# A change to a kernel

A Trainium2 kernel in Tile. Each change is traced through the code before it is run; then its result is given, and at the end why.

## The inputs

From the reference program:

~~~python
D_MODEL = 1024
BATCH = 1
SEQ = 256
DEPTH = 2
N_A_LAYERS = DEPTH // 2
N_B_LAYERS = DEPTH - N_A_LAYERS
CONV_WIDTH = 31
FOX_HEADS = 16
FOX_HEAD_DIM = D_MODEL // FOX_HEADS
MEM_LEN = 256
MEM_HEADS = 4
MEM_HEAD_DIM = D_MODEL // MEM_HEADS
D_FF = 4 * D_MODEL
Q_BLOCK = 128
RMS_EPS = 1e-6
LN_EPS = 1e-5
DEPTH_2 = 1
GLA_HEADS = 4
GLA_DK = D_MODEL // 16
GLA_DV = D_MODEL // 8
GLA_LOWRANK = 16
GLA_TAU = 16.0
GLA_CHUNK = 64
MOBA_HEADS = 4
MOBA_DH = 128
MOBA_BLOCK = 256
MOBA_TOPK = 3
MOBA_QCHUNK = 32
NUM_BUCKETS = 32
MAX_DISTANCE = 128
MAX_EXACT = NUM_BUCKETS // 2
D_FF_2 = 2816
FFN_RES = 0.5
EPS = 1e-6
N_MOD = 9
GLA_QK_W = GLA_HEADS * GLA_DK
GLA_V_W = GLA_HEADS * GLA_DV
MOBA_W = MOBA_HEADS * MOBA_DH
IN_SIZES = (GLA_QK_W, GLA_QK_W, GLA_V_W, GLA_LOWRANK, GLA_V_W, MOBA_W, MOBA_W, MOBA_W, D_MODEL, D_MODEL)
IN_WIDTH = sum(IN_SIZES)
_drawn_inputs = setup_inputs
def setup_inputs(seed=0):
    out = dict(first_inputs(seed))
    for name, value in second_inputs(seed + 1).items():
        if name != "x":
            out[name + "_2"] = value
    return out
def setup_inputs(seed=0):
    import zlib
    import numpy as np
    out = dict(_drawn_inputs(seed))
    spreads = {}
    factors = {'norm_mix_g': 2.958,
     'norm_mem_g': 8.0,
     'norm_memsrc_g': 8.0,
     'conv_pw1_b': 7.222,
     'conv_dw_b': 3.766,
     'conv_ln_g': 2.925,
     'conv_ln_b': 8.0,
     'kv_norm_g': 5.936,
     'b_ada_2': 6.522,
     'norm_ff1_2': 7.2,
     'norm_mix_2': 4.668,
     'b_gla_lr_2': 8.0,
     'gla_norm_2': 8.0,
     'rel_bias_2': 4.323,
     'norm_ff2_2': 7.532}
    for name, (base, spread) in spreads.items():
        noise = np.random.default_rng([zlib.crc32(name.encode()), seed]).standard_normal(out[name].shape)
        drawn = base * np.exp(spread * noise) if base else spread * noise
        out[name] = __import__('jax').numpy.asarray(drawn.astype(out[name].dtype))
    for name, factor in factors.items():
        out[name] = (out[name] * factor).astype(out[name].dtype)
    return out
~~~

## The kernel

This version passes the check below. Parts that the changes do not touch are left out, as marked.

~~~python
import math
from contextlib import ExitStack
import numpy as np
import concourse.bass as bass
import concourse.tile as tile
from concourse import mybir
F32 = mybir.dt.float32
F32R = mybir.dt.float32r
BF16 = mybir.dt.bfloat16
U8 = mybir.dt.uint8
AF = mybir.ActivationFunctionType
ALU = mybir.AluOpType
AX = mybir.AxisListType
PSUM = bass.MemoryType.PSUM
P = 128
S = 256
D = 1024
# ... lines 18 to 23 left out
ADA = 9
# ... lines 25 to 36 left out
def plan():
    L = []
    def ws(tag, w, l, cols):
# ... lines 40 to 195 left out
def consts():
    i = np.arange(P)
    ident = np.eye(P, dtype=np.float32)
# ... lines 199 to 230 left out
class Stream:
# ... lines 232 to 255 left out
    def _hs(self):
        kind, n = self.items[self.ph]
        if kind == "w":
            t = self.k.whp.tile([P, 2048], F32R, tag="wh", name="wh")
            self.k.nc.scalar.activation(t, self.raw[self.ph], AF.Copy)
            self.h[n] = t
        self.ph += 1
    def _ls(self):
        kind, n = self.items[self.pl]
        r = self.raw.pop(self.pl)
        if kind == "w":
            t = self.k.wlp.tile([P, 2048], F32R, tag="wl", name="wl")
            e = self.k.nc.gpsimd if self.pool_l[0] <= n < self.pool_l[1] else self.k.nc.vector
            e.tensor_tensor(t, r, self.h[n].bitcast(F32), op=ALU.subtract)
# ... lines 270 to 273 left out
    def pump(self, c, ha, la):
        def upto(x):
            return self.pos[min(x, self.n - 1)] + 1
        while self.ph < upto(c + ha):
            while self.pd <= self.ph:
                while self.pd >= self.pl + RAWB:
# ... lines 280 to 282 left out
        while self.pl < upto(c + la):
            self._ls()
        while self.pd < min(len(self.items), self.pl + RAWB):
            self._dma()
    def next(self, tag, ha=None, la=None):
        c = self.cur
        assert BIG[c][1] == tag, (BIG[c], tag)
# ... lines 290 to 296 stand in the diff
        self.stop, self.done = stop, False
    def vec(self, n, j=None):
        o, w = VEC[n]
        return self.vecs[:, o:o + w] if j is None else self.vecs[:, o + j:o + j + 1]
    def mm3(self, ps, terms):
        n = len(terms)
        for t, (lh, ll, rh, rl) in enumerate(terms):
            self.nc.tensor.matmul(ps, lh, rh, start=(t == 0), stop=False)
            self.nc.tensor.matmul(ps, lh, rl, start=False, stop=False)
            self.nc.tensor.matmul(ps, ll, rh, start=False, stop=(t == n - 1))
# ... lines 307 to 317 stand in the diff
                ps = self.psp.tile([P, 2, S], F32, tag="ps", name="ps")
                res.append(ps)
            self.mm3(ps[:, n % 2, :], [(wh[:, n, k], wl[:, n, k], h[:, k, :], l[:, k, :])
                                       for k in range(nk)])
        return res[0] if nt == 2 else res
    def new_acc(self):
        return [[self.accp.tile([P, 512], F32, tag="acc", name="acc") for _ in range(2)]
                for _ in range(2)]
    def as_mm(self, acc, T, half, wh, wl, j, h, l, first, last):
        nc = self.nc
        o = slice(half * 512, half * 512 + 512)
        ts = slice(T * P, T * P + P)
        nc.tensor.matmul(acc[T][half], h[:, ts], wh[:, j, o], start=first, stop=False)
        nc.tensor.matmul(acc[T][half], h[:, ts], wl[:, j, o], start=False, stop=False)
        nc.tensor.matmul(acc[T][half], l[:, ts], wh[:, j, o], start=False, stop=last)
    def as_full(self, acc, tag, hl2, first, last=False):
        wh, wl = self.S.next(tag)
        wh = wh.rearrange("p (j n) -> p j n", j=2)
        wl = wl.rearrange("p (j n) -> p j n", j=2)
        for j in range(2):
            for T in range(2):
# ... lines 339 to 362 stand in the diff
        g.tensor_tensor(out, out, self.mhalf[:, :n], op=ALU.pow)
# ... lines 364 to 395 stand in the diff
        return h, l
    def fpair(self):
        return (self.fp.tile([P, 2, S], F32R, tag="fh", name="fh"),
                self.fp.tile([P, 2, S], F32R, tag="fl", name="fl"))
    def split(self, hl, src):
        self.nc.scalar.activation(hl[0], src, AF.Copy)
        self.nc.vector.tensor_tensor(hl[1], src, hl[0].bitcast(F32), op=ALU.subtract)
    def kts(self, hl):
        h, l = hl
        return [(h[:, k, :], l[:, k, :]) for k in range(h.shape[1])]
    def ada_step(self, n, r):
        nc = self.nc
        v, q = divmod(n, 4)
        v = ADA_ORDER[v]
        if q == 0:
            self.ada_acc = self.adap.tile([P, D], F32, tag="acc_ada", name="acc_ada")
            nc.gpsimd.memset(self.ada_acc, 0.0)
            nc.sync.dma_start(self.ada_acc[0:1, :], self.i["b_ada"][:, v * D:(v + 1) * D])
        a = self.ada_acc
        for j in range(2):
            nc.vector.scalar_tensor_tensor(a, r[:, j * D:(j + 1) * D], self.cact[:, 2 * q + j:2 * q + j + 1], a,
                                           op0=ALU.mult, op1=ALU.add)
        if q == 3:
            self.ada_ready.append((v, a))
    def ada_finish(self):
        nc = self.nc
        while self.ada_ready:
            v, a = self.ada_ready.pop(0)
            if v % 3 == 2:
                g = a
                for half in range(2):
                    ps = self.psp.tile([P, 512], F32, tag="ps", name="psg")
                    nc.tensor.matmul(ps, self.ones, a[:, half * 512:half * 512 + 512], start=True, stop=True)
                    nc.scalar.activation(g[:, half * 512:half * 512 + 512], ps, AF.Copy,
                                         scale=1.0 if v == 5 else 0.5)
                self.gate[v // 3] = g
            else:
                ps = self.psp.tile([P, 8], F32, tag="ps", name="psc")
# ... lines 434 to 436 left out
                c = self.cols[:, v, :]
                if v % 3 == 0:
                    nc.vector.tensor_copy(c, ps)
                else:
                    nc.vector.scalar_tensor_tensor(c, ps, 1.0, self.vec(("n1", "nm", "n2")[v // 3]),
                                                   op0=ALU.add, op1=ALU.mult)
    def build(self):
        nc, tc = self.nc, self.tc
        with ExitStack() as ctx:
            E = ctx.enter_context
            self.cp = E(tc.tile_pool(name="cp", bufs=1))
            self.rawp = E(tc.tile_pool(name="rawp", bufs=RAWB))
            self.whp = E(tc.tile_pool(name="whp", bufs=WB))
            self.wlp = E(tc.tile_pool(name="wlp", bufs=WB))
            self.wk = E(tc.tile_pool(name="wk", bufs=2))
            self.t2 = E(tc.tile_pool(name="t2", bufs=5))
            self.setp = E(tc.tile_pool(name="setp", bufs=3))
            self.kvp = E(tc.tile_pool(name="kvp", bufs=4))
            self.accp = E(tc.tile_pool(name="accp", bufs=4, space=PSUM))
            self.psp = E(tc.tile_pool(name="psp", bufs=3, space=PSUM))
            dr = E(tc.tile_pool(name="dr", bufs=1, space=bass.MemoryType.DRAM))
            self.skew = [dr.tile([P, 384], F32, name=f"skew{h}") for h in range(4)]
            self.cvp = E(tc.tile_pool(name="cvp", bufs=1, space=PSUM))
# ... lines 460 to 463 left out
            n1 = [n for n, e in enumerate(BIG) if e[1] == ("mq", 0, 0)][0]
            nx = [n for n, e in enumerate(BIG) if e[1] == ("gu", 1, 0)][0]
            ny = [n for n, e in enumerate(BIG) if e[1] == (("dn", 1), 10)][0]
            nz = [n for n, e in enumerate(BIG) if e[1] == ("gq",)][0]
            at = [n1 + (nx - 4 - n1) * q // 28 for q in range(28)] + [nx + (ny - 4 - nx) * q // 4 for q in range(4)] \
                + [nz + 3 * q for q in range(4)]
# ... lines 470 to 475 stand in the diff
                self.conv(c0)
            self.adap = E(tc.tile_pool(name="adap", bufs=2))
            with ExitStack() as c1:
                self.block1(c1)
            if not self.done:
                self.block2()
            if self.stop:
                for T in range(2):
                    nc.sync.dma_start(self.out[T * P:(T + 1) * P, :], self.X[:, T, :])
    def at(self, name):
        if self.stop == name:
            self.done = True
        return self.done
    def start(self):
        nc, cp = self.nc, self.cp
        self.X = cp.tile([P, 2, D], F32, name="X")
        cst = cp.tile([P, 128 + 384 + 256 + 16], F32, name="cst")
        self.vecs = cp.tile([P, NVEC], F32, name="vecs")
        nc.sync.dma_start(self.X[:, 0, :], self.i["x"][0:P, :])
        nc.sync.dma_start(cst, self.i["cst"])
        nc.sync.dma_start(self.X[:, 1, :], self.i["x"][P:2 * P, :])
        nc.sync.dma_start(self.vecs, self.i["vec"])
        self.ident = cst[:, 0:128]
# ... lines 499 to 505 left out
        self.cols = cp.tile([P, ADA, 8], F32, name="cols")
        self.cact = cp.tile([P, 8], F32, name="cact")
        nc.scalar.activation(self.cact, self.vec("c"), AF.Silu)
    def block1(self, c1):
        nc, tc = self.nc, self.tc
        if self.at("conv"):
            return
        self.fp = c1.enter_context(tc.tile_pool(name="fp", bufs=3))
        self.att = c1.enter_context(tc.tile_pool(name="att", bufs=2))
        self.mem(0)
        if self.at("mem0"):
            return
        self.ff(0)
        if self.at("ff0"):
            return
        self.fox()
        if self.at("fox"):
            return
        self.mem(1)
        if self.at("mem1"):
# ... lines 526 to 529 left out
    def mem_chunk(self, l, which, i):
        nc = self.nc
        ps = self.ws(("mk" if which == "k" else "mv", l, i), self.memT[l])
        if (l, which) not in self.KV:
            self.KV[l, which] = self.kvp.tile([P, 8, S], F32, tag="kv", name="kv")
        kv = self.KV[l, which]
        if which == "k":
            nc.scalar.activation(kv[:, 2 * i:2 * i + 2, :], ps, AF.Copy)
        else:
            vt = self.t2.tile([P, 2, S], F32, tag="t2", name="vt")
            nc.scalar.activation(vt, ps, AF.Copy)
            pt = self.psp.tile([P, 2, S], F32, tag="ps", name="pt")
# ... lines 542 to 550 left out
    def conv(self, cc):
        nc, tc = self.nc, self.tc
        cvp = cc.enter_context(tc.tile_pool(name="conv", bufs=1))
# ... lines 554 to 556 left out
        mt = self.kvp.tile([P, 8, S], F32, tag="kv", name="mem")
# ... lines 558 to 566 left out
        xn = [self.wk.tile([P, D], F32, tag="xn", name="xn") for _ in range(2)]
        for T in range(2):
# ... lines 569 to 573 left out
        bp2 = self.wk.tile([P, D], F32, tag="xn", name="bp2")
# ... lines 575 to 604 left out
        self.S.pool_l = (3, 18)
        for i in range(8):
            ps = self.ws(("pw1", i), A)
            sg = self.t2.tile([P, S], F32, tag="t2", name="sg")
# ... lines 609 to 620 left out
        def ln_tr(upto):
            nonlocal trs
            while trs < upto:
                f = trs
                for T in range(2):
                    nc.tensor.transpose(lnp[T][f // 4][:, (f % 4) * P:(f % 4 + 1) * P],
                                        Y[:, f, T * P:(T + 1) * P], self.ident)
# ... lines 628 to 631 left out
        for q in range(8 + FILL["ln"]):
# ... lines 633 to 636 left out
            if lnp is None:
                lnp = self.new_acc()
# ... lines 639 to 643 left out
        r2 = cvp.tile([P, 2], F32, name="r2")
        yn = [self.wk.tile([P, D], F32, tag="xn", name="yn") for _ in range(2)]
        for T in range(2):
            nc.vector.bn_aggr(mv[:, T, :], bst[:, T])
            nc.gpsimd.tensor_scalar(r2[:, T:T + 1], mv[:, T, 1:2], LN_EPS, None, op0=ALU.add)
            nc.gpsimd.tensor_tensor(r2[:, T:T + 1], r2[:, T:T + 1], self.mhalf[:, 0:1], op=ALU.pow)
            for half in range(2):
                nc.vector.tensor_scalar(yn[T][:, half * 512:half * 512 + 512], lnp[T][half], mv[:, T, 0:1],
                                        r2[:, T:T + 1], op0=ALU.subtract, op1=ALU.mult)
        B = self.new_set()
        for b in range(4):
            pt = self.psp.tile([P, 2, S], F32, tag="ps", name="pt")
            for j in range(2):
                for T in range(2):
                    nc.tensor.transpose(pt[:, j, T * P:(T + 1) * P], yn[T][:, (2 * b + j) * P:(2 * b + j + 1) * P],
                                        self.ident)
            s = self.t2.tile([P, 2, S], F32, tag="t2", name="s")
            for j in range(2):
                k = 2 * b + j
                nc.scalar.activation(s[:, j, :], pt[:, j, :], AF.Silu, scale=self.vec("lng", k),
                                     bias=self.vec("lnb", k))
            nc.vector.tensor_copy(B[0][:, 2 * b:2 * b + 2, :], s)
            nc.vector.tensor_tensor(B[1][:, 2 * b:2 * b + 2, :], s, B[0][:, 2 * b:2 * b + 2, :].bitcast(F32),
                                    op=ALU.subtract)
        acc = self.new_acc()
        self.as_gemm(acc, "pw2", 4, self.kts(B), *self.resid_feed(acc, "mem0", "mem0"))
    def feed_pair(self, src, outs, bs=range(4)):
        nc = self.nc
        for b in bs:
            pt = self.psp.tile([P, 2, S], F32, tag="ps", name="pt")
            for j in range(2):
                for T in range(2):
                    nc.tensor.transpose(pt[:, j, T * P:(T + 1) * P], src[T][:, (2 * b + j) * P:(2 * b + j + 1) * P],
                                        self.ident)
            for (h, l), g in outs:
# ... lines 679 to 684 stand in the diff
        for c in range(n - 2):
            self.as_full(acc, (tag, c), kt[2 * c:2 * c + 2], c == 0)
        self.as_pair(acc, [(tag, n - 2), (tag, n - 1)], kt[2 * n - 4:], n == 2, done, feed)
    def resid_feed(self, acc, *gains):
        nc = self.nc
        ss = self.wk.tile([P, 2], F32, tag="ss", name="ss")
        self.rr = self.wk.tile([P, 2], F32, tag="rr", name="rr")
        rr = self.rr
        outs = []
        seen = {}
        for g in gains:
            if g not in seen:
                seen[g] = self.new_set()
                outs.append((seen[g], self.vec(g)))
        self.hl = [o[0] for o in outs]
# ... lines 700 to 708 stand in the diff
        return done, feed
    def mem(self, l):
        nc = self.nc
        hl, rr = self.hl[0], self.rr
        self.filler(FILL[f"mem{l}"])
        sc = self.wk.tile([P, 4], F32, tag="sc", name="sc")
        nc.gpsimd.tensor_scalar(sc[:, 0:2], rr, 1.0 / 16, None, op0=ALU.mult)
        nc.gpsimd.tensor_scalar(sc[:, 2:4], rr, -1.0 / 16, None, op0=ALU.mult)
        K, V = self.KV[l, "k"], self.KV[l, "v"]
        st = {}
        def q(i):
            ps = self.ws(("mq", l, i), hl)
            qt = self.t2.tile([P, 2, S], F32, tag="t2", name="qt")
            nc.scalar.activation(qt, ps, AF.Copy)
            st["q", i] = qt
        def scores(i):
            ps = self.psp.tile([P, 2, S], F32, tag="ps", name="sps")
            qt = st.pop(("q", i))
# ... lines 727 to 731 left out
            nc.vector.reduce_max(m[:, 0:2], ps, axis=AX.X)
            nc.vector.tensor_tensor(m[:, 2:4], m[:, 0:2], sc[:, 2:4], op=ALU.mult)
            p = self.t2.tile([P, 2, S], F32, tag="t2", name="p")
            for T in range(2):
                nc.scalar.activation(p[:, T, :], ps[:, T, :], AF.Exp, scale=sc[:, T:T + 1],
                                     bias=m[:, 2 + T:3 + T], accum_out=m[:, 4 + T:5 + T])
            nc.vector.reciprocal(m[:, 6:8], m[:, 4:6])
            for T in range(2):
                nc.vector.tensor_scalar(p[:, T, :], p[:, T, :], m[:, 6 + T:7 + T], None, op0=ALU.mult)
            st["p", i] = p
        def av(i):
            p = st.pop(("p", i))
            pt = self.psp.tile([P, 2, S], F32, tag="ps", name="ptp")
            for t in range(2):
                for T in range(2):
                    nc.tensor.transpose(pt[:, t, T * P:(T + 1) * P], p[:, T, t * P:(t + 1) * P], self.ident)
            pT = self.t2.tile([P, 2, S], F32, tag="t2", name="pT")
            nc.scalar.activation(pT, pt, AF.Copy)
            ps = self.cvp.tile([P, 2, S], F32, tag="cv", name="ops")
            for d in range(2):
                for t in range(2):
                    nc.tensor.matmul(ps[:, d, :], V[:, 4 * t + i, d * P:(d + 1) * P], pT[:, t, :],
                                     start=(t == 0), stop=(t == 1))
            o = self.fpair()
            self.split(o, ps)
            st["o", i] = o
        q(0)
        q(1)
        scores(0)
        q(2)
        scores(1)
        av(0)
        q(3)
        scores(2)
        av(1)
        acc = self.new_acc()
        self.as_full(acc, (("mo", l), 0), self.kts(st["o", 0]), True)
        scores(3)
        av(2)
        self.as_full(acc, (("mo", l), 1), self.kts(st["o", 1]), False)
        av(3)
        self.ada_finish()
        done, feed = self.resid_feed(acc, f"ff{l}")
        self.as_pair(acc, [(("mo", l), 2), (("mo", l), 3)], self.kts(st["o", 2]) + self.kts(st["o", 3]),
                     False, done, feed)
    def ff(self, l):
        nc = self.nc
        hl = self.hl[0]
        r2 = self.wk.tile([P, 2], F32, tag="r2", name="r2")
        nc.gpsimd.tensor_tensor(r2, self.rr, self.rr, op=ALU.mult)
        if l == 0:
            self.filler(FILL["ff0"])
        acc = None
        F = {}
        if l == 0:
            nxt = ("kvn", "mix1")
        else:
            nxt = None
            fg = self.wk.tile([P, D], F32, tag="xn", name="fg")
            nc.sync.dma_start(fg, self.i["fin1"].partition_broadcast(P))
        for i in range(16 + FFLAG):
            if i < 16:
                ps = self.ws(("w1", l, i), hl)
                t = self.t2.tile([P, 2, S], F32, tag="t2", name="t")
                nc.scalar.activation(t, ps, AF.Relu)
                f = self.t2.tile([P, 2, S], F32, tag="t2", name="f")
                F[i] = self.fpair()
                nc.scalar.activation(F[i][0], t, AF.Square)
                nc.vector.tensor_tensor(f, t, t, op=ALU.mult)
                nc.vector.tensor_tensor(F[i][1], f, F[i][0].bitcast(F32), op=ALU.subtract)
            j = i - FFLAG
            if j >= 0:
                if acc is None:
                    acc = self.new_acc()
                if j < 14:
                    self.as_full(acc, (("w2", l), j), self.kts(F.pop(j)), j == 0)
            if j % 2 == 0:
                self.ada_finish()
        if nxt is not None:
            _, feed = self.resid_feed(acc, *nxt)
        else:
            feed = None
        def done(T, half):
            o = slice(half * 512, half * 512 + 512)
            nc.vector.scalar_tensor_tensor(self.X[:, T, o], acc[T][half], r2[:, T:T + 1], self.X[:, T, o],
                                           op0=ALU.mult, op1=ALU.add)
            if l == 1 and half == 1:
                ss = self.wk.tile([P, 2], F32, tag="ss", name="ss")
                rr = self.wk.tile([P, 2], F32, tag="rr", name="rr")
                self.sumsq(T, ss)
                self.rstd(ss[:, T:T + 1], rr[:, T:T + 1], 1)
                nc.vector.scalar_tensor_tensor(self.X[:, T, :], self.X[:, T, :], rr[:, T:T + 1], fg,
                                               op0=ALU.mult, op1=ALU.mult)
                self.norm_x(T)
# ... lines 826 to 836 stand in the diff
        rr = self.wk.tile([P, 2], F32, tag="rr", name="rr")
        self.sumsq(T, ss)
        self.rstd(ss[:, T:T + 1], rr[:, T:T + 1], 1)
        self.xn[T] = self.wk.tile([P, D], F32, tag="xn", name="xn")
        nc.vector.tensor_scalar(self.xn[T], self.X[:, T, :], rr[:, T:T + 1], None, op0=ALU.mult)
    def small_w(self, dram):
        nc = self.nc
        h = self.wk.tile([P, 8, P], F32R, tag="xn", name="sh")
        l = self.wk.tile([P, 8, P], F32R, tag="xn", name="sl")
        for q in range(2):
            r = self.t2.tile([P, 4, P], F32, tag="t2", name="sr")
            nc.sync.dma_start(r.rearrange("p a b -> p (a b)"), dram[:, 512 * q:512 * q + 512])
            k = slice(4 * q, 4 * q + 4)
            nc.scalar.activation(h[:, k, :], r, AF.Copy)
            nc.vector.tensor_tensor(l[:, k, :], r, h[:, k, :].bitcast(F32), op=ALU.subtract)
        return h, l
    def small_ws(self, w, hl):
        ps = self.psp.tile([P, S], F32, tag="ps", name="pss")
        self.mm3(ps, [(w[0][:, k, :], w[1][:, k, :], hl[0][:, k, :], hl[1][:, k, :]) for k in range(8)])
        return ps
    def log_sigmoid(self, z, out):
        nc = self.nc
        sh = [P] + list(z.shape[1:])
        m = self.t2.tile(sh, F32, tag="t2", name="m")
        nc.vector.tensor_scalar(m, z, 0.0, None, op0=ALU.min)
        nc.vector.scalar_tensor_tensor(out, m, 2.0, z, op0=ALU.mult, op1=ALU.subtract)
        nc.scalar.activation(out, out, AF.Exp)
        nc.scalar.activation(out, out, AF.Ln, bias=1.0)
        nc.vector.tensor_tensor(out, m, out, op=ALU.subtract)
    def soft(self, sp, m):
        nc = self.nc
        nc.vector.tensor_scalar(m[:, 2:4], m[:, 0:2], -1.0, None, op0=ALU.mult)
        for T, sl in enumerate((slice(0, 128), slice(128, 384))):
            nc.scalar.activation(sp[:, sl], sp[:, sl], AF.Exp, bias=m[:, 2 + T:3 + T],
                                 accum_out=m[:, 4 + T:5 + T])
        nc.vector.reciprocal(m[:, 6:8], m[:, 4:6])
        for T, sl in enumerate((slice(0, 128), slice(128, 384))):
            nc.vector.tensor_scalar(sp[:, sl], sp[:, sl], m[:, 6 + T:7 + T], None, op0=ALU.mult)
    def fox(self):
        nc = self.nc
        hk, hq = self.hl
        rr = self.rr
        at = self.att
        fgw = self.small_w(self.i["fgw"])
        self.filler(FILL["fox"])
        scr = self.setp.tile([P, 2048], F32, tag="hs", name="scr")
        scf = self.setp.tile([P, 8, S], F32R, tag="ls", name="scf")
        trir = scf[:, 0, :]
        nc.scalar.activation(trir, self.tri, AF.Copy)
        dg = self.t2.tile([P, 2, P], F32, tag="t2", name="dg")
        for T in range(2):
            nc.vector.tensor_scalar(dg[:, T, :], self.ident, rr[:, T:T + 1], None, op0=ALU.mult)
        ps = self.psp.tile([P, S], F32, tag="ps", name="psr")
        nc.tensor.matmul(ps, self.ones, dg.rearrange("p a b -> p (a b)"), start=True, stop=True)
        Rr = scr[:, 1536:2048].rearrange("p (a b) -> p a b", a=2)
        nc.scalar.activation(Rr[:, 0, :], ps, AF.Copy)
        nc.scalar.activation(Rr[:, 1, :], ps, AF.Copy, scale=0.125)
        V = self.kvp.tile([P, 2, D], F32, tag="kv", name="foxv")
        acc = self.new_acc()
        k8 = self.kts(hk)
        self.as_pair(acc, [("fv", 0), ("fv", 1)], k8[0:4], True, None, None, final=False)
        def done(T, half):
            nc.scalar.activation(V[:, T, half * 512:half * 512 + 512], acc[T][half], AF.Copy,
                                 scale=rr[:, T:T + 1])
        self.as_pair(acc, [("fv", 2), ("fv", 3)], k8[4:8], False, done, None)
        ps = self.small_ws(fgw, hk)
        z = self.t2.tile([P, S], F32, tag="t2", name="z")
        nc.vector.tensor_tensor(z, ps, Rr[:, 0, :], op=ALU.mult)
        nc.vector.tensor_scalar(z, z, self.vec("fb"), None, op0=ALU.add)
        lf = self.t2.tile([P, S], F32, tag="t2", name="lf")
        self.log_sigmoid(z, lf)
        kq = self.kvp.tile([P, 8, S], F32, tag="kv", name="kq")
        def gemm(c, which):
            ps = self.ws(("f" + which, c), hk if which == "k" else hq)
            o = (c % 2) * 4 + (0 if which == "k" else 2)
            r = Rr[:, 0 if which == "k" else 1, :]
            nc.vector.tensor_tensor(kq[:, o:o + 2, :], ps, r[:, None, :].to_broadcast([P, 2, S]), op=ALU.mult)
        gemm(0, "k")
        pl = self.psp.tile([P, 2, P], F32, tag="ps", name="pl")
        for T in range(2):
            nc.tensor.transpose(pl[:, T, :], lf[:, T * P:(T + 1) * P], self.ident)
# ... lines 918 to 920 left out
        pc = self.psp.tile([P, S], F32, tag="ps", name="pc")
        nc.tensor.matmul(pc, lh[:, 0, :], trir, start=True, stop=False)
        nc.tensor.matmul(pc, ll[:, 0, :], trir, start=False, stop=True)
        nc.tensor.matmul(pc[:, P:], lh[:, 1, :], trir[:, :P], start=False, stop=False, skip_group_check=True)
        nc.tensor.matmul(pc[:, P:], ll[:, 1, :], trir[:, :P], start=False, stop=True, skip_group_check=True)
# ... lines 926 to 928 left out
        nc.scalar.activation(CL[0:32, :], ch[0:32, :].bitcast(F32), AF.Copy)
        nc.scalar.activation(CL[32:64, :], cl[32:64, :].bitcast(F32), AF.Copy)
        nc.scalar.activation(CL[64:128, :], one[64:128].to_broadcast([64, S]), AF.Copy)
        nc.scalar.activation(R[0:64, :], one[0:64].to_broadcast([64, S]), AF.Copy)
        nc.scalar.activation(R[64:96, :], ch[64:96, :].bitcast(F32), AF.Copy, scale=-1.0)
        nc.scalar.activation(R[96:128, :], cl[96:128, :].bitcast(F32), AF.Copy, scale=-1.0)
        st = {}
        def rh(h):
            if h < 16:
                t = scf[:, 7 if h % 2 else 1, :]
                nc.scalar.activation(t, R.bitcast(F32), AF.Copy, scale=self.delta[:, h:h + 1])
                st["r", h] = t
        def score(h):
            c, j = divmod(h, 4)
            o = (c % 2) * 4 + j // 2
            pp = slice(64 * (j % 2), 64 * (j % 2) + 64)
            ps = self.psp.tile([P, 384], F32, tag="ps", name="sps")
            r = st.pop(("r", h))
            for sl, q in ((slice(0, 128), slice(0, 128)), (slice(128, 384), slice(128, 256))):
# ... lines 948 to 958 left out
        def av(h):
            c, j = divmod(h, 4)
            sp = st.pop(("p", h))
            pt = self.psp.tile([P, 384], F32, tag="ps", name="ptp")
            for b in range(3):
                nc.tensor.transpose(pt[:, b * P:(b + 1) * P], sp[:, b * P:(b + 1) * P], self.ident)
            pT = self.t2.tile([P, 384], F32, tag="t2", name="pT")
# ... lines 966 to 972 left out
            nc.tensor.matmul(o[pp, j // 2, P:], V[:, 1, vs], pT[:, S:], start=False, stop=True,
                             skip_group_check=True)
# ... lines 975 to 986 left out
        for p, (c, w) in enumerate(((1, "k"), (1, "q"), (2, "k"), (2, "q"), (3, "k"), (3, "q"))):
# ... lines 988 to 990 left out
        acc = self.new_acc()
        self.as_full(acc, ("fo", 0), self.kts(st["f", 0]), True)
        pair(7)
        self.as_full(acc, ("fo", 1), self.kts(st["f", 1]), False)
        pair(8)
        self.ada_finish()
        done, feed = self.resid_feed(acc, "mem1")
        self.as_pair(acc, [("fo", 2), ("fo", 3)], self.kts(st["f", 2]) + self.kts(st["f", 3]), False, done, feed)
    def block2(self):
# ... lines 1000 to 1003 left out
        if self.at("sw1"):
# ... lines 1005 to 1008 left out
        if self.at("mix"):
# ... lines 1010 to 1013 left out
        self.at("sw2")
    def mod_feed(self, acc, v, gate):
        nc = self.nc
        hs = self.new_set()
        self.hl = [hs]
        self.xn = {}
        def done(T, half):
            o = slice(half * 512, half * 512 + 512)
            t = self.t2.tile([P, 512], F32, tag="t2", name="t")
            nc.vector.tensor_tensor(t, acc[T][half], gate[:, o], op=ALU.mult)
# ... lines 1024 to 1031 stand in the diff
        hl = self.hl[0]
        acc = None
        F = {}
        if t == 2:
            fin = self.wk.tile([P, D], F32, tag="xn", name="fin")
            nc.sync.dma_start(fin, self.i["fin2"].partition_broadcast(P))
        for i in range(22):
            ps = self.ws(("gu", t, i), hl)
            if i % 2 == 0:
                F[i // 2] = self.fpair()
            s = self.t2.tile([P, S], F32, tag="t2", name="s")
            nc.scalar.activation(s, ps[:, 0, :], AF.Silu)
            f = self.t2.tile([P, S], F32, tag="t2", name="f")
            nc.vector.tensor_tensor(f, s, ps[:, 1, :], op=ALU.mult)
# ... lines 1046 to 1048 left out
            if i % 2 == 1 and 0 <= j < 9:
                if acc is None:
                    acc = self.new_acc()
                self.as_full(acc, (("dn", t), j), self.kts(F.pop(j)), j == 0)
# ... lines 1053 to 1055 left out
        if t == 1:
            done, feed = self.mod_feed(acc, 3, self.gate[0])
        else:
            gate = self.gate[2]
            feed = None
            def done(T, half):
                o = slice(half * 512, half * 512 + 512)
                u = self.t2.tile([P, 512], F32, tag="t2", name="t")
                nc.vector.tensor_tensor(u, acc[T][half], gate[:, o], op=ALU.mult)
                nc.vector.tensor_tensor(self.X[:, T, o], u, self.X[:, T, o], op=ALU.add)
                if half == 1 and self.stop != "sw2":
                    ss = self.wk.tile([P, 2], F32, tag="ss", name="ss")
                    rr = self.wk.tile([P, 2], F32, tag="rr", name="rr")
                    self.sumsq(T, ss)
                    self.rstd(ss[:, T:T + 1], rr[:, T:T + 1], 1)
                    nc.vector.scalar_tensor_tensor(self.X[:, T, :], self.X[:, T, :], rr[:, T:T + 1], fin,
# ... lines 1072 to 1078 stand in the diff
        ku = self.kts(u)
        kv = [self.kvp.tile([P, 2048], F32, tag="kv", name=f"mixkv{j}") for j in range(4)]
        gvmv = kv[0].rearrange("p (t n) -> p t n", t=2)
        SG = kv[1][:, 0:1024].rearrange("p (t n) -> p t n", t=2)
        gq = kv[1][:, 1024:1536].rearrange("p (f n) -> p f n", f=2)
        gk = kv[1][:, 1536:2048].rearrange("p (f n) -> p f n", f=2)
        A = kv[2][:, 0:1536].rearrange("p (a h n) -> p a h n", a=3, h=4)
        mq = kv[3][:, 0:1024].rearrange("p (h n) -> p h n", h=4)
        mk = kv[3][:, 1024:2048].rearrange("p (h n) -> p h n", h=4)
# ... lines 1088 to 1090 left out
        e1 = self.setp.tile([P, 2048], F32, tag="hs", name="e1")
# ... lines 1092 to 1095 left out
        K7 = kv[2][:, 1536:1792].rearrange("p (f n) -> p f n", f=2)
# ... lines 1097 to 1100 left out
        lrw = kv[2][0:33, 1536:1792]
        aug = kv[2][0:33, 1792:2048]
        rel = mx.tile([32, 4], F32, name="rel")
        for q in range(2):
            t = self.t2.tile([P, 4, P], F32, tag="t2", name="t")
# ... lines 1106 to 1110 left out
        for q in range(3):
            t = self.t2.tile([P, 3, P], F32, tag="t2", name="t")
            nc.sync.dma_start(t.rearrange("p a b -> p (a b)"), self.i["dmask"][:, 384 * q:384 * q + 384])
            nc.scalar.activation(dm[:, 3 * q:3 * q + 3, :], t, AF.Copy)
        nc.gpsimd.memset(A[:, 0:2], 0.0)
        oh = self.t2.tile([32, 384], F32, tag="t2", name="oh")
        nc.sync.dma_start(oh, self.i["onehot"])
        for h in range(4):
            rl = self.t2.tile([32, P], F32, tag="t2", name="rl")
            nc.vector.tensor_copy(rl, rel[:, h:h + 1].to_broadcast([32, P]))
            ps = self.psp.tile([P, 384], F32, tag="ps", name="psb")
            nc.tensor.matmul(ps, rl, oh, start=True, stop=True)
            bt = self.t2.tile([P, 384], F32, tag="t2", name="bt")
            nc.scalar.activation(bt, ps, AF.Copy)
# ... lines 1125 to 1128 left out
            nc.gpsimd.tensor_tensor(BM[:, h, P:], BM[:, h, P:], self.cm[:, 0:P], op=ALU.add)
        acc = self.new_acc()
        self.as_pair(acc, [("vv", 0), ("vv", 1)], ku[0:4], True, None, None, final=False)
        def done(T, half):
            nc.scalar.activation(gvmv[:, T, half * 512:half * 512 + 512], acc[T][half], AF.Copy)
        self.as_pair(acc, [("vv", 2), ("vv", 3)], ku[4:8], False, done, None)
        glw = self.small_w(self.i["glw"])
        ps = self.ws(("gq",), u)
        nc.scalar.activation(gq, ps, AF.Copy, scale=0.125)
        ps = self.ws(("gk",), u)
        nc.scalar.activation(gk, ps, AF.Copy)
        ps = self.small_ws(glw, u)
        nc.gpsimd.memset(aug[32:33, :], 1.0)
        nc.scalar.activation(aug[0:32, :], ps[0:32, :], AF.Copy)
        zp = self.psp.tile([P, 2, S], F32, tag="ps", name="zp")
        for T in range(2):
            nc.tensor.matmul(zp[:, T, :], aug[:, T * P:(T + 1) * P], lrw, start=True, stop=True)
        z = self.t2.tile([P, 2, S], F32, tag="t2", name="z")
        nc.scalar.activation(z, zp, AF.Copy)
        la = self.t2.tile([P, 2, S], F32, tag="t2", name="la")
# ... lines 1149 to 1152 left out
        def decay(n):
            f, T = divmod(n, 2)
            fs = slice(f * P, f * P + P)
            E, Q = Et[n % 2], Qt[n % 2]
            for b in range(2):
                ps = self.psp.tile([P, 512], F32, tag="ps", name="psd")
# ... lines 1159 to 1167 left out
                nc.scalar.activation(E[:, 4 * b:4 * b + 4, :], ps.rearrange("p (a b) -> p a b", a=4), AF.Exp,
                                     scale=1.0 / 16)
            ts = slice(T * P, T * P + P)
# ... lines 1171 to 1174 left out
        def gla_scores(n):
            f, T = divmod(n, 2)
            Q = Qt[n % 2]
            ts = slice(T * P, T * P + P)
            for b in range(2):
                pss = [self.accp.tile([P, 4, P], F32, tag="acc", name="psg") for _ in range(2)]
                for v in range(4):
                    lv = 4 * b + v
                    for hh in range(2):
                        pp = slice(64 * hh, 64 * hh + 64)
                        kk, qq = (Kt[pp, lv, :], Q[pp, lv, :]) if lv < 7 else (gk[pp, f, ts], gq[pp, f, ts])
# ... lines 1186 to 1192 left out
                    ps = self.accp.tile([P, P], F32, tag="acc", name="psx")
# ... lines 1194 to 1197 left out
            ps = self.psp.tile([P, 4, P], F32, tag="ps", name="pso")
# ... lines 1199 to 1208 left out
            og = self.t2.tile([P, 4, P], F32, tag="t2", name="og")
# ... lines 1210 to 1213 left out
        def gla_tr(T):
            og = st.pop(("og", T))
            pt = self.psp.tile([P, 4, P], F32, tag="ps", name="pt")
            for h in range(4):
                nc.tensor.transpose(pt[:, h, :], og[:, h, :], self.ident)
            ts = slice(T * P, T * P + P)
            self.split((oa[0][:, :, ts], oa[1][:, :, ts]), pt)
        def mscore(h):
            ps = self.psp.tile([P, 384], F32, tag="ps", name="sps")
            sp = self.t2.tile([P, 384], F32, tag="t2", name="sp")
# ... lines 1224 to 1233 left out
        def mav(h):
            sp = st.pop(("p", h))
            pt = self.psp.tile([P, 384], F32, tag="ps", name="ptp")
            for b in range(3):
                nc.tensor.transpose(pt[:, b * P:(b + 1) * P], sp[:, b * P:(b + 1) * P], self.ident)
            pT = self.t2.tile([P, 384], F32, tag="t2", name="pT")
# ... lines 1240 to 1245 left out
            nc.tensor.matmul(o[:, h % 2, P:], gvmv[:, 1, vs], pT[:, S:], start=False, stop=True,
                             skip_group_check=True)
# ... lines 1248 to 1274 left out
        acc = [[self.accp.tile([P, 512], F32, tag="acc", name="acc")] for _ in range(2)]
        for c in range(2):
            wh, wl = self.S.next(("og", c))
            wh = wh.rearrange("p (j n) -> p j n", j=4)
            wl = wl.rearrange("p (j n) -> p j n", j=4)
            for j in range(4):
                for T in range(2):
                    h, l = ku[4 * c + j]
                    self.as_mm(acc, T, 0, wh, wl, j, h, l, c == 0 and j == 0, c == 1 and j == 3)
# ... lines 1284 to 1288 left out
        for T in range(2):
            nc.scalar.activation(SG[:, T, :], acc[T][0], AF.Silu)
            g3 = SG[:, T, :].rearrange("p (h n) -> p h n", h=4)
            nc.vector.tensor_tensor(g3, g3, gln[:, None, :].to_broadcast([P, 4, P]), op=ALU.mult)
        mav(3)
        mg = None
        for r in range(2):
            SA = self.wk.tile([P, 4, S], F32, tag="xn", name="SA")
            SB = self.wk.tile([P, 4, S], F32, tag="xn", name="SB")
# ... lines 1298 to 1308 left out
            if mg is None:
                mg = self.new_set()
            m1 = []
            for j, ps in enumerate(self.ws(("bra", r), oa, 4, 4)):
                m = self.t2.tile([P, 2, S], F32, tag="t2", name="m1")
                nc.vector.tensor_tensor(m, ps, SA[:, 2 * j:2 * j + 2, :], op=ALU.mult)
                m1.append(m)
            for j, ps in enumerate(self.ws(("brb", r), ob, 4, 4)):
                m = self.t2.tile([P, 2, S], F32, tag="t2", name="m2")
                nc.vector.tensor_tensor(m, ps, SB[:, 2 * j:2 * j + 2, :], op=ALU.mult)
                nc.vector.tensor_tensor(m, m, m1[j], op=ALU.add)
                k = slice(4 * r + 2 * j, 4 * r + 2 * j + 2)
                self.split((mg[0][:, k, :], mg[1][:, k, :]), m)
        acc = self.new_acc()
        km = self.kts(mg)
        self.as_full(acc, ("wo", 0), km[0:2], True)
# ... lines 1325 to 1331 stand in the diff
    cst, dm, lm, oh = consts()
    fgw = np.zeros((P, 8, P), np.float32)
    w = a["kvf_w"][:, 2048:2064].reshape(8, P, 16).transpose(1, 0, 2)
    for g in range(4):
        fgw[:, :, 32 * g:32 * g + 16] = w
    glw = np.zeros((P, 8, P), np.float32)
    glw[:, :, :16] = a["w_in_2"][0][:, GLR:GLR + 16].reshape(8, P, 16).transpose(1, 0, 2)
# ... lines 1339 to 1349 left out
def kernel(**inputs):
# ... lines 1351 to 1356 left out
    out = nc.dram_tensor("out", (S, D), F32, kind="ExternalOutput").ap()
# ... lines 1358 to 1360 left out
    return r.results[0]["out"].reshape(1, S, D)
~~~

## The check

Each version is built for the chip and then run in the instruction-level simulator with its race detector on. The run must end, and the outputs must be finite and agree with the reference within bounds. A version can fail by a data race, a semaphore race, a deadlock, NaN or inf, wrong values, a read of memory that it has not written, or a refusal by the build. The simulator fills memory that was never written with NaN and refuses most reads of bytes that still belong to an earlier tile. Tile gives a tile its slot at its first write; tiles of one tag take their slots in the order in which the code first writes them, while other ready work may be reordered; a deadlock over slots is found when the kernel is built.

## Change 1, to the kernel above

~~~diff
--- before.py
+++ after.py
@@ -290,7 +290,7 @@
         self.pump(c, HA if ha is None else ha, LA if la is None else la)
         self.cur += 1
         return self.h.pop(c), self.l.pop(c)
-HA, LA, RAWB, WB = 2, 1, 3, 3
+HA, LA, RAWB, WB = 2, 2, 3, 3
 class Kern:
     def __init__(self, tc, i, out, dbg=None, stop=None):
         self.tc, self.nc, self.i, self.out = tc, tc.nc, i, out
@@ -307,11 +307,27 @@
     def run_bg(self, n):
         for _ in range(min(n, len(self.bg))):
             self.bg.pop(0)()
+    def flush(self):
+        if self.pending is not None:
+            f, self.pending = self.pending, None
+            f()
     def ws(self, tag, hl, nt=2, nk=8):
+        nc = self.nc
         wh, wl = self.S.next(tag)
         wh = wh.rearrange("p (n k m) -> p n k m", n=nt, k=nk)
         wl = wl.rearrange("p (n k m) -> p n k m", n=nt, k=nk)
         h, l = hl
+        if self.pending is not None:
+            ps = self.psp.tile([P, 2, S], F32, tag="ps", name="ps")
+            for k in range(nk):
+                if k == nk // 2:
+                    self.flush()
+                for n in range(2):
+                    for q, (a, b) in enumerate(((wh, h), (wh, l), (wl, h))):
+                        nc.tensor.matmul(ps[:, n, :], a[:, n, k], b[:, k, :],
+                                         start=(k == 0 and n == 0 and q == 0), stop=(k == nk - 1 and q == 2),
+                                         skip_group_check=True)
+            return ps
         res = []
         for n in range(nt):
             if n % 2 == 0:
@@ -339,24 +355,37 @@
                 for half in range(2):
                     self.as_mm(acc, T, half, wh, wl, j, hl2[j][0], hl2[j][1],
                                first and j == 0, last and j == 1)
-    def as_pair(self, acc, tags, hl4, firsts, done, feed=None, final=True):
+    def as_pair(self, acc, tags, hl4, firsts, done, feed=None, final=True, whole=False):
         ws = []
         for n, t in enumerate(tags):
             wh, wl = self.S.next(t, *((1, 1) if n else ()))
             ws.append((wh.rearrange("p (j n) -> p j n", j=2), wl.rearrange("p (j n) -> p j n", j=2)))
-        for T in range(2):
-            for half in range(2):
-                for c in range(2):
-                    for j in range(2):
-                        h, l = hl4[2 * c + j]
-                        self.as_mm(acc, T, half, ws[c][0], ws[c][1], j, h, l,
-                                   firsts and c == 0 and j == 0, final and c == 1 and j == 1)
-                if T == 1 and half == 0 and feed is not None:
-                    feed(0)
-                if done is not None:
-                    done(T, half)
+        def group(T, half, at):
+            for n in range(4):
+                if n in at and feed is not None:
+                    for x in at[n]:
+                        feed(*x)
+                c, j = divmod(n, 2)
+                h, l = hl4[n]
+                self.as_mm(acc, T, half, ws[c][0], ws[c][1], j, h, l,
+                           firsts and n == 0, final and n == 3)
+            if done is not None:
+                done(T, half)
+        group(0, 0, {})
+        group(0, 1, {})
+        self.flush()
+        if whole:
+            group(1, 0, {})
+            group(1, 1, {2: [(0, 0), (0, 1)]})
+            last = [(1, 0), (1, 1)]
+        else:
+            group(1, 0, {2: [(0, 0)]})
+            group(1, 1, {1: [(0, 1)], 3: [(1, 0)]})
+            last = [(1, 1)]
         if feed is not None:
-            feed(1)
+            self.pending = lambda: [feed(*x) for x in last]
+            if whole:
+                self.flush()
     def rstd(self, ss, out, n=2, eps=RMS_EPS, dim=D):
         g = self.nc.gpsimd
         g.tensor_scalar(out, ss, 1.0 / dim, eps, op0=ALU.mult, op1=ALU.add)
@@ -364,32 +393,32 @@
     def sumsq(self, T, ss):
         j = self.wk.tile([P, D], BF16, tag="junk", name="junk", bufs=1)
         self.nc.scalar.activation(j, self.X[:, T, :], AF.Square, accum_out=ss[:, T:T + 1])
-    def feed(self, T, src, outs, mod=None):
+    def feed(self, T, b, src, outs, mod=None):
         nc = self.nc
         ts = slice(T * P, T * P + P)
-        for b in range(2):
-            pt = self.psp.tile([P, 4, P], F32, tag="ps", name="pt")
-            for j in range(4):
-                k = 4 * b + j
-                nc.tensor.transpose(pt[:, j, :], src[:, k * P:(k + 1) * P], self.ident)
+        ks = range(4 * b, 4 * b + 4)
+        pt = self.psp.tile([P, 4, P], F32, tag="ps", name="pt")
+        for j, k in enumerate(ks):
+            nc.tensor.transpose(pt[:, j, :], src[:, k * P:(k + 1) * P], self.ident)
+        if mod is None:
             for (h, l), g in outs:
-                for j in range(4):
-                    k = 4 * b + j
-                    if mod is None:
-                        nc.scalar.activation(h[:, k, ts], pt[:, j, :], AF.Copy, scale=g[:, k:k + 1])
-                        nc.vector.scalar_tensor_tensor(l[:, k, ts], pt[:, j, :], g[:, k:k + 1],
-                                                       h[:, k, ts].bitcast(F32),
-                                                       op0=ALU.mult, op1=ALU.subtract)
-                if mod is not None:
-                    u = self.t2.tile([P, 4, P], F32, tag="t2", name="u")
-                    for j in range(4):
-                        k = 4 * b + j
-                        nc.scalar.activation(h[:, k, ts], pt[:, j, :], AF.Identity,
-                                             scale=g[:, k:k + 1], bias=mod[:, k:k + 1])
-                        nc.vector.tensor_scalar(u[:, j, :], pt[:, j, :], g[:, k:k + 1], mod[:, k:k + 1],
-                                                op0=ALU.mult, op1=ALU.add)
-                    kk = slice(4 * b, 4 * b + 4)
-                    nc.vector.tensor_tensor(l[:, kk, ts], u, h[:, kk, ts].bitcast(F32), op=ALU.subtract)
+                for j, k in enumerate(ks):
+                    nc.scalar.activation(h[:, k, ts], pt[:, j, :], AF.Copy, scale=g[:, k:k + 1])
+            for (h, l), g in outs:
+                for j, k in enumerate(ks):
+                    nc.vector.scalar_tensor_tensor(l[:, k, ts], pt[:, j, :], g[:, k:k + 1],
+                                                   h[:, k, ts].bitcast(F32), op0=ALU.mult, op1=ALU.subtract)
+            return
+        (h, l), g = outs[0]
+        u = self.t2.tile([P, 4, P], F32, tag="t2", name="u")
+        for j, k in enumerate(ks):
+            nc.scalar.activation(h[:, k, ts], pt[:, j, :], AF.Identity, scale=g[:, k:k + 1],
+                                 bias=mod[:, k:k + 1])
+        for j, k in enumerate(ks):
+            nc.vector.tensor_scalar(u[:, j, :], pt[:, j, :], g[:, k:k + 1], mod[:, k:k + 1],
+                                    op0=ALU.mult, op1=ALU.add)
+        kk = slice(4 * b, 4 * b + 4)
+        nc.vector.tensor_tensor(l[:, kk, ts], u, h[:, kk, ts].bitcast(F32), op=ALU.subtract)
     def new_set(self):
         h = self.setp.tile([P, KT, S], F32R, tag="hs", name="hs")
         l = self.setp.tile([P, KT, S], F32R, tag="ls", name="ls")
@@ -470,6 +499,7 @@
             self.S.set_order(len(BIG), at)
             self.bg = []
             self.ada_ready = []
+            self.pending = None
             self.gate = {}
             self.start()
             with ExitStack() as c0:
@@ -679,6 +709,8 @@
                 for j in range(2):
                     k = 2 * b + j
                     nc.scalar.activation(h[:, k, :], pt[:, j, :], AF.Copy, scale=g[:, k:k + 1])
+                for j in range(2):
+                    k = 2 * b + j
                     nc.vector.scalar_tensor_tensor(l[:, k, :], pt[:, j, :], g[:, k:k + 1],
                                                    h[:, k, :].bitcast(F32), op0=ALU.mult, op1=ALU.subtract)
     def as_gemm(self, acc, tag, n, kt, done, feed):
@@ -700,9 +732,9 @@
         def done(T, half):
             o = slice(half * 512, half * 512 + 512)
             nc.vector.tensor_tensor(self.X[:, T, o], acc[T][half], self.X[:, T, o], op=ALU.add)
-        def feed(T):
-            self.feed(T, self.X[:, T, :], outs)
-            if T == 1:
+        def feed(T, b):
+            self.feed(T, b, self.X[:, T, :], outs)
+            if (T, b) == (1, 1):
                 for t in range(2):
                     self.sumsq(t, ss)
                 self.rstd(ss, rr)
@@ -826,11 +858,11 @@
         if l == 1:
             hs = self.new_set()
             self.hl = [hs]
-            def feed(T):
-                self.feed(T, self.xn[T], [(hs, self.cols[:, 1, :])], self.cols[:, 0, :])
+            def feed(T, b):
+                self.feed(T, b, self.xn[T], [(hs, self.cols[:, 1, :])], self.cols[:, 0, :])
             self.xn = {}
         F4 = self.kts(F.pop(14)) + self.kts(F.pop(15))
-        self.as_pair(acc, [(("w2", l), 14), (("w2", l), 15)], F4, False, done, feed)
+        self.as_pair(acc, [(("w2", l), 14), (("w2", l), 15)], F4, False, done, feed, whole=(l == 1))
     def norm_x(self, T):
         nc = self.nc
         ss = self.wk.tile([P, 2], F32, tag="ss", name="ss")
@@ -1024,8 +1056,8 @@
             nc.vector.tensor_tensor(self.X[:, T, o], t, self.X[:, T, o], op=ALU.add)
             if half == 1:
                 self.norm_x(T)
-        def feed(T):
-            self.feed(T, self.xn[T], [(hs, self.cols[:, v + 1, :])], self.cols[:, v, :])
+        def feed(T, b):
+            self.feed(T, b, self.xn[T], [(hs, self.cols[:, v + 1, :])], self.cols[:, v, :])
         return done, feed
     def swiglu(self, t):
         nc = self.nc
@@ -1072,7 +1104,7 @@
                                                    op0=ALU.mult, op1=ALU.mult)
                     nc.sync.dma_start(self.out[T * P:(T + 1) * P, :], self.X[:, T, :])
         self.as_pair(acc, [(("dn", t), 9), (("dn", t), 10)], self.kts(F.pop(9)) + self.kts(F.pop(10)),
-                     False, done, feed)
+                     False, done, feed, whole=True)
     def mixing(self):
         nc, mx = self.nc, self.mx
         u = self.hl[0]
@@ -1325,7 +1357,7 @@
         self.as_full(acc, ("wo", 1), km[2:4], False)
         self.ada_finish()
         done, feed = self.mod_feed(acc, 6, self.gate[1])
-        self.as_pair(acc, [("wo", 2), ("wo", 3)], km[4:8], False, done, feed)
+        self.as_pair(acc, [("wo", 2), ("wo", 3)], km[4:8], False, done, feed, whole=True)
 TAPS = 15
 def host_arrays(inputs):
     a = {k: np.asarray(v) for k, v in inputs.items()}
~~~

### Trace

**Step 1, the hunks in order.**
- `LA` goes from 1 to 2. This affects tag "wl" (bufs WB = 3) and the time at which raw slots (RAWB = 3) are freed.
- `flush` is new, and `ws` gains a branch for `self.pending is not None`. The branch uses one "ps" tile [P, 2, S] F32, 2048 bytes a partition, which is one bank.
- `as_pair` becomes `group`, calls feed in pieces, leaves the last piece in `self.pending`, and takes `whole`.
- `feed(T, b)` handles four 128-column chunks: one "ps" tile, and one "t2" tile when `mod` is given.
- `self.pending = None` is set in `build`.
- `feed_pair` gets its loop split in two.
- `resid_feed.feed(T, b)` runs sumsq and rstd only at (1, 1).
- The feeds in `ff` and `mod_feed` take b. `whole=True` is passed for ff with l == 1, for swiglu and for "wo".

**Step 2, LA = 2.** Can "wl" need a fourth slot? At `next` for c, wl tiles up to c+2 are made, so c, c+1 and c+2 are live, which is three. In `as_pair`, the first `next` is at c and reaches c+2. The second is at c+1 with (1, 1) and also reaches c+2. The next call, for c+2, makes c+3 and c+4 in the slots of c and c+1, whose matmuls are already written by then. `_ls` needs `self.h[n]`, and `ph` is pumped to c+ha with ha at least la, so h exists. Lines 280 to 282 are left out; earlier calls of `_ls` there would free raw slots sooner and make "wl" tiles sooner. No fault appears here.

**Step 3, the pending branch of `ws`.** Are the accumulation bits right? The first matmul (k=0, n=0, q=0) has start=True and covers columns 0 to 255 of the bank. The PSUM page of the Trainium skill states that such a start clears the bits of the whole 2 KiB bank for the quadrants written. The n=1 half therefore finds clear bits at k=0, q=0 and overwrites, then accumulates. No second start follows. The sum over k=0..7 and three terms is complete.

Is `b[:, k, :]` written in time? k=0..3 needs feed(0,0) and feed(1,0). k=4 triggers `flush`, giving feed(1,1), and k=4..7 also needs feed(0,1). All are written before use. During the flush the open "ps" tile and one "pt" are held, two of three slots. The branch assumes nt=2. The nt=4 calls ("bra", "brb") come after a `whole` pair that left nothing pending.

**Step 4, `as_pair` order.** For whole=False: group(0,0) and group(0,1) finish X[:,0,:]. Then feed(0,0) comes at n=2 of group(1,0), which ends with done(1,0). In group(1,1), feed(0,1) comes at n=1 and feed(1,0) at n=3. The latter reads X[:,1,0:512], which done(1,0) wrote. feed(1,1) waits in pending, and done(1,1) precedes it.

For whole=True, feed(0,0) and feed(0,1) read xn[0], which `norm_x(0)` wrote in done(0,1). feed(1,0) and feed(1,1) are flushed after done(1,1). Every transposed source is therefore written before it is read. The first "fv" pair: T=0 groups use token columns 0 to 127 of `hk`, chunks 0 to 3, fed already. `self.flush()` precedes the T=1 groups. That ordering closes as well.

**Step 5, operands of the new feed.** The operations are the former ones regrouped: ScalarE and VectorE read PSUM, and the outputs are F32R tiles in SBUF. VectorE's two-tensor forms have one PSUM input (`pt`) and one SBUF input (h). `outs[0]` fits the mod callers, which pass one entry. The `feed_pair` split leaves h[:, k] written before l[:, k] reads it. These are legal.

**Step 6, what else feed(1,1) carries.** The deferred piece does more than fill chunks 4 to 7. Under `if (T, b) == (1, 1):` it runs `self.sumsq(t, ss)` for both T and `self.rstd(ss, rr)`. That is the only writer of the `rr` tile made by `self.rr = self.wk.tile([P, 2], F32, tag="rr", name="rr")`. Each reader of `self.rr` therefore has to come after a flush.

Before the change, `feed(1)` ran at the end of `as_pair`, so `rr` was written on return. Now `as_pair` returns with `rr` unwritten unless `whole` is set. The readers are traced next.

**Step 7, mem(0) after conv.** `mem` takes `rr = self.rr`, calls `self.filler(FILL[f"mem{l}"])`, then reads `rr` in `nc.gpsimd.tensor_scalar(sc[:, 0:2], rr, 1.0 / 16, ...)`. If the filler runs at least one `mem_chunk`, its `ws` flushes pending. The body of `filler` and the values in FILL are left out, so this reader stays open. The same holds for mem(1) and for `dg` in `fox`, which also follows a filler.

**Step 8, ff(0) after mem(0).** `mem` ends with `self.as_pair(acc, [(("mo", l), 2), (("mo", l), 3)], ..., False, done, feed)`, without `whole`. On return `self.pending` holds feed(1,1) for the `rr` created by `resid_feed(acc, "ff0")`. Back in `block1`, `if self.at("mem0"): return` only compares a name, and `self.ff(0)` follows.

Its first lines are `hl = self.hl[0]`, the r2 tile, and `nc.gpsimd.tensor_tensor(r2, self.rr, self.rr, op=ALU.mult)`. The call `self.filler(FILL["ff0"])` stands after that line, and the first `ws` of the w1 loop later still.

Is there any flush between? `flush` is called in `ws` and `as_pair` only among the printed lines, and neither stands between the end of `mem` and this multiply. No line is left out in that stretch. So the multiply is written before any write of that tile.

Could Tile's ordering rescue it? Dependencies follow code order. The read comes first, so the later rstd write is ordered after the read as a write after read, and cannot be moved ahead of it. The tile gets its slot at its first write, so at the read it owns no bytes at all. Any bytes there are the NaN fill or an earlier "rr" tile, which the simulator refuses.

**Step 9, the remaining places.** ff(1) repeats the pattern after mem(1): r2 is computed at once from a pending `rr`, with no filler at all. swiglu and `mixing` follow whole pairs, and their norms sit in `done`, so they carry no such read. The final swiglu has feed None, so pending stays None.

**Step 10, weighing.** The certain fault is the read of `self.rr` at the top of `ff(0)`, ahead of its only write in the deferred feed(1,1). It holds on every schedule, because it is fixed by code order. The open readers in `mem` and `fox` are the same kind. NaN through r2 into X would be a consequence, but the read of an unwritten tile is met first. The forecast is a failure as a read of memory that this version has not written.

Verdict before the run: it reads memory that it has not written, or goes out of bounds (chance of passing: 4 in 100).

### Result

The version read memory that it had not written, or went out of bounds.

~~~text
RuntimeError: Attempt to read data for sbuf tensor rr_2392 (id: 193) accessed memory that's uninitialized
~~~

## Trying a fix

Steps 6 and 8 found this: `rr_2392` (id 193) is an "rr" tile read while its only writer, `rstd`, waits in pending. Which read the message met is not printed. Moving the reads past the first `ws`, and flushing in `fox`, also closes steps 7 and 9.

~~~diff
--- before.py
+++ after.py
@@ -745,6 +745,4 @@
         self.filler(FILL[f"mem{l}"])
         sc = self.wk.tile([P, 4], F32, tag="sc", name="sc")
-        nc.gpsimd.tensor_scalar(sc[:, 0:2], rr, 1.0 / 16, None, op0=ALU.mult)
-        nc.gpsimd.tensor_scalar(sc[:, 2:4], rr, -1.0 / 16, None, op0=ALU.mult)
         K, V = self.KV[l, "k"], self.KV[l, "v"]
         st = {}
@@ -789,4 +787,6 @@
             st["o", i] = o
         q(0)
+        nc.gpsimd.tensor_scalar(sc[:, 0:2], rr, 1.0 / 16, None, op0=ALU.mult)
+        nc.gpsimd.tensor_scalar(sc[:, 2:4], rr, -1.0 / 16, None, op0=ALU.mult)
         q(1)
         scores(0)
@@ -811,5 +811,4 @@
         hl = self.hl[0]
         r2 = self.wk.tile([P, 2], F32, tag="r2", name="r2")
-        nc.gpsimd.tensor_tensor(r2, self.rr, self.rr, op=ALU.mult)
         if l == 0:
             self.filler(FILL["ff0"])
@@ -825,4 +824,6 @@
             if i < 16:
                 ps = self.ws(("w1", l, i), hl)
+                if i == 0:
+                    nc.gpsimd.tensor_tensor(r2, self.rr, self.rr, op=ALU.mult)
                 t = self.t2.tile([P, 2, S], F32, tag="t2", name="t")
                 nc.scalar.activation(t, ps, AF.Relu)
@@ -912,4 +913,5 @@
         fgw = self.small_w(self.i["fgw"])
         self.filler(FILL["fox"])
+        self.flush()
         scr = self.setp.tile([P, 2048], F32, tag="hs", name="scr")
         scf = self.setp.tile([P, 8, S], F32R, tag="ls", name="scf")
~~~

Every printed reader of `self.rr` now follows a flush: `sc` after `q(0)`, `r2` after the first "w1" `ws`, `dg` and the scale in `done` of `fox` after an explicit one. `sc` is first used in `scores(0)` and `r2` in `done`, both later. No tile is added, and the flush inside `ws` holds two of three "ps" slots. The risk is a second fault hidden in left-out lines, perhaps over slots or the LA = 2 pumping; a pass is more likely. Chance of passing: 84 in 100.

The patched version passed the check.

The pass confirms that the moved reads and the flush cure the fault in the simulator; the patched version was not run on a chip. It does not show which reader the message met, nor which hunk was needed. The explicit flush in `fox` does nothing if the left-out filler has already flushed. Otherwise it places the last feed piece before the T = 0 groups of the first "fv" pair in code order, where change 1 had it after them. The printed code shows no further reader to mend.

## Why change 1 failed

The rule comes from the code and the message: in code order, the call that writes a tile must stand before the tile's readers. A closure held in `self.pending` writes nothing until it is called. In the original kernel, `feed(1)` ended `as_pair` and wrote `rr` before returning, which protected the same readers.

A chip's output could be wrong too (not run): the code multiplies by whatever bytes lie there.

The trace in hindsight. The forecast of a failing read was right. Steps 6 and 8 decided it, and both hold. Two details of step 5 are false. It calls the outputs F32R tiles, but `u` is made as F32. It also gives VectorE's two-tensor forms one PSUM and one SBUF input, but in the `mod` case `nc.vector.tensor_tensor(l[:, kk, ts], u, h[:, kk, ts].bitcast(F32), op=ALU.subtract)` reads two SBUF tiles. That form is in the original kernel too, so the step's conclusion stands. Step 7 rested on the left-out filler body and FILL values and said so; the runs do not settle whether `mem` or `fox` also read early. The patched version keeps `LA`, the pending branch of `ws` and the feed order, so its pass supports the conclusions of steps 2 to 5 in the simulator.

To carry over. When a change defers a closure, list everything the closure writes, small statistics included, and check that each reader that needs those values stands, in code order, after the call that runs the closure.
